# A change to a kernel

A Trainium2 kernel in raw Bass for eight cores. Each change is traced through the code before it is run; then its result is given, and at the end why.

## The inputs

From the reference program:

~~~python
D_MODEL = 1024
BATCH = 16
SEQ = 2048
DEPTH = 1
D_RNN = D_MODEL
H_R = 16
DH_R = D_RNN // H_R
RG_C = 8.0
CONV_W = 4
D_M = D_MODEL
H_M = 4
DH_M = D_M // H_M
CHUNK = 128
IN_SIZES = [D_RNN, D_RNN, D_M, D_M, D_M, H_M, H_M, D_MODEL, D_MODEL]
D_IN = sum(IN_SIZES)
EPS = 1e-6
def setup_inputs(seed: int = 0) -> dict:
    key = jax.random.key(seed)
    ks = jax.random.split(key, 24)
    L = DEPTH
    nrm = lambda k, shape, scale: jax.random.normal(k, shape, jnp.float32) * scale
    u = jax.random.uniform(ks[9], (L, D_RNN), jnp.float32, minval=0.9, maxval=0.999)
    s = u ** (1.0 / RG_C)
    rg_lambda = jnp.log(s) - jnp.log1p(-s)
    ml_b_f = jnp.broadcast_to(jnp.linspace(3.0, 6.0, H_M, dtype=jnp.float32), (L, H_M)) + nrm(ks[16], (L, H_M), 0.01)
    return {
        "x": nrm(ks[0], (BATCH, SEQ, D_MODEL), 1.0),
        "g_pre": 1.0 + nrm(ks[1], (L, D_MODEL), 0.05),
        "w_in": nrm(ks[2], (L, D_MODEL, D_IN), D_MODEL ** -0.5),
        "rg_conv_w": nrm(ks[3], (L, CONV_W, D_RNN), CONV_W ** -0.5),
        "rg_conv_b": nrm(ks[4], (L, D_RNN), 0.02),
        "rg_w_a": nrm(ks[5], (L, H_R, DH_R, DH_R), DH_R ** -0.5),
        "rg_b_a": nrm(ks[6], (L, D_RNN), 0.02),
        "rg_w_x": nrm(ks[7], (L, H_R, DH_R, DH_R), DH_R ** -0.5),
        "rg_b_x": nrm(ks[8], (L, D_RNN), 0.02),
        "rg_lambda": rg_lambda,
        "ml_conv_w": nrm(ks[10], (L, CONV_W, D_M), CONV_W ** -0.5),
        "ml_conv_b": nrm(ks[11], (L, D_M), 0.02),
        "ml_w_q": nrm(ks[12], (L, H_M, DH_M, DH_M), DH_M ** -0.5),
        "ml_w_k": nrm(ks[13], (L, H_M, DH_M, DH_M), DH_M ** -0.5),
        "ml_w_v": nrm(ks[14], (L, H_M, DH_M, DH_M), DH_M ** -0.5),
        "ml_b_i": nrm(ks[15], (L, H_M), 0.1),
        "ml_b_f": ml_b_f,
        "ml_norm_g": 1.0 + nrm(ks[17], (L, D_M), 0.05),
        "ml_skip": 1.0 + nrm(ks[18], (L, D_M), 0.05),
        "w_branch_r": nrm(ks[19], (L, D_RNN, D_MODEL), D_RNN ** -0.5),
        "w_branch_m": nrm(ks[20], (L, D_M, D_MODEL), D_M ** -0.5),
        "w_out": nrm(ks[21], (L, D_MODEL, D_MODEL), D_MODEL ** -0.5),
        "g_post": 1.0 + nrm(ks[22], (L, D_MODEL), 0.05),
    }
~~~

## The kernel

This version passes the check below. Parts that the changes do not touch are left out, as marked.

~~~python
import numpy as np
from contextlib import ExitStack
import concourse.bass as bass
import concourse.mybir as mybir
from concourse.bass_utils import run_bass_kernel_spmd
F32 = mybir.dt.float32
BF16 = mybir.dt.bfloat16
ALU = mybir.AluOpType
AF = mybir.ActivationFunctionType
D = 1024
KC = 8
T = 512
NSUB = 4
H = 4
EPS = 1e-6
NRING = 14
NYR = 14
NYM = 14
MATS = ("rx", "rz", "mx", "mz", "mo", "gr", "gm", "br", "bm", "wo")
PV_GPRE, PV_RCB, PV_RBA, PV_RBX, PV_LAM, PV_MCB, PV_MNG, PV_MSK = range(8)
PV_RCW = 8
PV_MCW = 12
NPV = 16
class Queue:
    def __init__(self, eng, ride):
        self.eng = eng
        self.ride = ride
        self.passed = {}
        self.held = None
    def wait_ge(self, sem, value):
        if value <= 0 or self.passed.get(sem.name, 0) >= value:
            return
        self.passed[sem.name] = value
        if self.held is not None:
            self.eng.wait_ge(*self.held)
        self.held = (sem, value)
        if not self.ride:
            self.stand()
    def stand(self):
        if self.held is not None:
            self.eng.wait_ge(*self.held)
            self.held = None
    def on(self, inst):
        if self.held is not None:
            inst._wait_ge(*self.held)
            self.held = None
        return inst
    def act(self, out, in_, func, **kw):
        if "accum_out" in kw:
            self.stand()
        return self.on(self.eng.activation(out, in_, func, **kw))
    def tt(self, out, a, b, op):
        return self.on(self.eng.tensor_tensor(out, a, b, op))
    def ts(self, out, a, s1, s2, op0, op1=None):
        if s2 is None:
            return self.on(self.eng.tensor_scalar(out, a, s1, None, op0))
        return self.on(self.eng.tensor_scalar(out, a, s1, s2, op0, op1))
    def stt(self, out, a, s, b, op0, op1):
        return self.on(self.eng.scalar_tensor_tensor(out, a, s, b, op0, op1))
    def scan(self, out, d0, d1, init, op0, op1):
        return self.on(self.eng.tensor_tensor_scan(out, d0, d1, init, op0, op1))
    def cp(self, out, in_):
        return self.on(self.eng.tensor_copy(out, in_))
    def memset(self, ap, val):
        return self.on(self.eng.memset(ap, val))
    def dma(self, out, in_, **kw):
        self.stand()
        return self.eng.dma_start(out=out, in_=in_, **kw)
def units_of(step, t, i, s):
    if step in ("MX", "MZ", "RX", "RZ"):
        return (step.lower(), 2 * i + s, 1)
    if step == "MO" and s == 0:
        return ("mo", 2 * i, 2)
    if step in ("GR", "GM", "BR", "BM"):
        return (step.lower(), i, 1)
    if step == "WO" and i % 2 == 0:
        return ("wo", 4 * s, 4)
    return None
def gap_steps(t, h, NT):
    gaps = [[] for _ in range(10)]
    if h == 3 and t < NT - 1:
        gaps[1] += [("GA", t + 1, 0, 0)]
    if t > 0:
        merge = [(k, t - 1, d, 0) for d in range(KC) for k in ("GM", "GR", "BM", "BR")]
        counts = ((2, 0, 2, 2, 2, 0, 0, 1, 1, 2), (2, 1, 1, 2, 1, 0, 0, 0, 0, 1),
                  (2, 1, 1, 2, 2, 0, 0, 0, 0, 1), (0, 1, 1, 1, 0, 0, 0, 0, 0, 0))
        done = sum(sum(c) for c in counts[:h])
        for gap, n in zip(gaps, counts[h]):
            for _ in range(n):
                gap.append(merge[done])
                done += 1
    if h in (1, 2) and t < NT - 1:
# ... lines 93 to 111 left out
        gaps[6] += [("MX", n, i, 1)]
        gaps[7] += [("RX", n, i, 0)]
        gaps[8] += [("RX", n, i, 1)]
    if h == 3 and t > 0:
        p = t - 1
        for s in range(NSUB):
            gaps[4 + s] += [("WO", p, s, 0), ("WO", p, s, 1), ("WM", p, s, 0)]
            gaps[5 + s] += [("WY", p, s, 0)]
    return gaps
def period(t, h, prev, gaps):
    if prev:
        yield ("E0", *prev, 0)
    yield ("CV", t, h, 0)
    if prev:
# ... lines 126 to 160 left out
    yield ("VV", t, h, 0)
    yield from gaps[3]
    yield ("MO", t, h, 0)
    yield ("KB", t, h, 1)
    yield ("VV", t, h, 1)
    yield ("RA", t, h, 0)
    yield from gaps[4]
    yield ("MO", t, h, 1)
    yield ("LC", t, h, 0)
    yield ("L0", t, h, 0)
    yield from gaps[5]
    for s in range(1, NSUB):
        yield ("LC", t, h, s)
        yield ("L0", t, h, s)
        yield ("L2", t, h, s - 1)
# ... lines 176 to 178 left out
    yield ("RS", t, h, 0)
    yield ("L2", t, h, 3)
    yield from gaps[9]
    if t == 0 and h < 3:
        yield ("QW", t, h + 1, 0)
def steps(NT):
    yield ("X1", 0, 0, 0)
    for s in range(NSUB):
        if s < NSUB - 1:
            yield ("X1", 0, 0, s + 1)
        yield ("X2", 0, 0, s)
        yield ("X3", 0, 0, s)
    yield ("DM", -1, 3, 0)
    yield ("DR", -1, 3, 0)
    yield ("GA", 0, 0, 0)
    yield ("MX", 0, 0, 0)
    yield ("MX", 0, 0, 1)
    yield ("GB", 0, 0, 0)
    yield ("RX", 0, 0, 0)
    yield ("GB", 0, 1, 0)
    yield ("RX", 0, 0, 1)
    yield ("GB", 0, 2, 0)
    prev = None
    for t in range(NT):
        for h in range(H):
            yield from period(t, h, prev, gap_steps(t, h, NT))
            prev = (t, h)
    p = NT - 1
    yield ("E0", *prev, 0)
    yield ("GM", p, 0, 0)
    yield ("RB", *prev, 0)
    yield ("E1", *prev, 0)
    yield ("EH", *prev, 0)
    yield ("RB", *prev, 1)
    yield ("RZ", *prev, 0)
    yield ("RY", *prev, 0)
    yield ("ET", *prev, 0)
    yield ("RZ", *prev, 1)
    yield ("RY", *prev, 1)
    yield ("GR", p, 0, 0)
    yield ("BM", p, 0, 0)
    yield ("BR", p, 0, 0)
    for d in range(1, KC):
        for k in ("GM", "GR", "BM", "BR"):
            yield (k, p, d, 0)
    for s in range(NSUB):
        yield ("WO", p, s, 0)
        if s > 0:
            yield ("WY", p, s - 1, 0)
        yield ("WO", p, s, 1)
        yield ("WM", p, s, 0)
    yield ("WY", p, 3, 0)
def build(NSEQ, S):
    NTILE = S // T
    NT = NSEQ * NTILE
    STEPS = list(steps(NT))
    nc = bass.Bass("TRN2", target_bir_lowering=False)
    es = ExitStack()
    def dram(name, shape, dt, kind):
        return nc.dram_tensor(name, list(shape), dt, kind=kind).ap()
    x_d = dram("x", [NSEQ * S, D], F32, "ExternalInput")
    wbig_d = dram("wbig", [40, 2, 128, KC, 128], F32, "ExternalInput")
    wqkv_d = dram("wqkv", [3, 128, 8, 256], F32, "ExternalInput")
    wgate_d = dram("wgate", [2, 128, 8, 128], F32, "ExternalInput")
# ... lines 243 to 248 left out
    out_d = dram("out", [NSEQ * S, D], F32, "ExternalOutput")
    wbf_d = dram("wbf", [40, 2, 128, KC, 128], BF16, "Internal")
    def sb(name, shape, dt=F32):
        return es.enter_context(nc.sbuf_tensor("s_" + name, list(shape), dt))
    ring = sb("ring", [128, NRING, KC, 128], BF16)
    xt = sb("xt", [128, 3, D])
# ... lines 255 to 274 left out
    wv = sb("wv", [128, 8, 256], BF16)
    wa = sb("wa", [128, 8, 128], BF16)
    wx = sb("wx", [128, 8, 128], BF16)
# ... lines 278 to 288 left out
    u32 = sb("u32", [128, 2, T])
# ... lines 290 to 305 left out
    c32 = sb("c32", [128, 2, T])
# ... lines 307 to 322 left out
    trm = sb("trm", [128, 2, T])
    y1 = sb("y1", [128, T])
    yT = sb("yT", [128, KC, T], BF16)
    obuf = sb("obuf", [128, D])
# ... lines 327 to 329 left out
    wqT = yT[:, 0:4, :].rearrange("p a (b c) -> p (a b) c", b=2)
    wkT = yT[:, 4:8, :].rearrange("p a (b c) -> p (a b) c", b=2)
    def gate_rows(t):
        if t == 0:
            return trm[0:4, 0, :], y1[0:4, :], trm[0:4, 1, :]
        return c32[0:4, 0, :], xs[0:4, :].bitcast(F32), c32[0:4, 1, :]
    wif32 = szm[:, 0, 0:64].rearrange("p (a b) -> p a b", b=8)
    ps = es.enter_context(nc.psum_tensor("ps", [128, 8, 512], F32))
    def bank(b):
        return ps[:, b, :]
    def bank_bf(b):
        return ps[:, b, :].bitcast(BF16)
    def sem(name):
        return es.enter_context(nc.semaphore(name))
    ld_const, ld_wif, ld_head0, ld_heads = [sem(n) for n in ("ld_const", "ld_wif", "ld_head0", "ld_heads")]
    ld_ring = [sem("ld_ring%d" % i) for i in range(NRING)]
    st_ring = [sem("st_ring%d" % i) for i in range(NRING)]
    ld_cast = [sem("ld_cast%d" % i) for i in range(NRING)]
    ld_gpost = sem("ld_gpost")
    ld_x = [sem("ld_x0"), sem("ld_x1"), sem("ld_x2"), sem("ld_x3")]
    ld_res = [sem("ld_res0"), sem("ld_res1"), sem("ld_res2")]
    st_out = [sem("st_out0"), sem("st_out1"), sem("st_out2")]
    pe_xT, pe_if, pe_gt, pe_rx, pe_ru, pe_rg, pe_rz = [
        sem(n) for n in ("pe_xT", "pe_if", "pe_gt", "pe_rx", "pe_ru", "pe_rg", "pe_rz")]
    pe_mx, pe_mc, pe_mz, pe_q, pe_qw, pe_kb, pe_vv, pe_mo = [
        sem(n) for n in ("pe_mx", "pe_mc", "pe_mz", "pe_q", "pe_qw", "pe_kb", "pe_vv", "pe_mo")]
    pe_dc, pe_p, pe_hT, pe_gr, pe_br, pe_gm, pe_bm, pe_wo = [
        sem(n) for n in ("pe_dc", "pe_p", "pe_hT", "pe_gr", "pe_br", "pe_gm", "pe_bm", "pe_wo")]
    a_pt, a_ss, a_xs, a_lf, a_ex, a_u, a_ti, a_a, a_sq, a_tz = [
        sem(n) for n in ("a_pt", "a_ss", "a_xs", "a_lf", "a_ex", "a_u", "a_ti", "a_a", "a_sq", "a_tz")]
    a_c, a_cb, a_mz, a_q, a_v, a_to, a_C, a_hn, a_tf, a_ss2 = [
        sem(n) for n in ("a_c", "a_cb", "a_mz", "a_q", "a_v", "a_to", "a_C", "a_hn", "a_tf", "a_ss2")]
    v_set, v_xnT, v_gst, v_g, v_gx, v_rh, v_wt, v_rxb, v_u, v_b, v_hs, v_hh, v_yr = [
        sem(n) for n in ("v_set", "v_xnT", "v_gst", "v_g", "v_gx", "v_rh", "v_wt", "v_rxb", "v_u", "v_b",
                         "v_hs", "v_hh", "v_yr")]
    v_mxb, v_qw, v_kb, v_wn, v_sm, v_C, v_hm, v_den, v_bn, v_mv, v_ep, v_nm, v_t1, v_ym = [
        sem(n) for n in ("v_mxb", "v_qw", "v_kb", "v_wn", "v_sm", "v_C", "v_hm", "v_den", "v_bn", "v_mv", "v_ep", "v_nm",
                         "v_t1", "v_ym")]
    v_y1, v_y2, v_yT, v_ob = [sem(n) for n in ("v_y1", "v_y2", "v_yT", "v_ob")]
    p_set, p_rstd, p_dgR, p_hoR, p_hiR, p_dgM, p_hoM, p_hiM, p_c0, p_h0, p_scm, p_rs, p_ms, p_m2, p_rs2, p_out, p_wif = [
        sem(n) for n in ("p_set", "p_rstd", "p_dgR", "p_hoR", "p_hiR", "p_dgM", "p_hoM", "p_hiM", "p_c0", "p_h0",
                         "p_scm", "p_rs", "p_ms", "p_m2", "p_rs2", "p_out", "p_wif")]
    ROUND = (0, 1, 2, 3, 6)
    BANK_L = (4, 7)
    BANK_DC = 5
    groups = []
    for st, t, i, s in STEPS:
# ... lines 377 to 422 left out
    BANK = {key: ROUND[k % 5] for k, (key, _) in enumerate(groups)}
    EMPTIED = {key: (groups[k - 5][1] if k >= 5 else []) for k, (key, _) in enumerate(groups)}
    def used_up(st, t, i, s):
        g = 4 * t + i
        n = 2 * g + s
        return {"MX": (pe_mx, n + 1), "MZ": (pe_mz, n + 1), "RX": (pe_rx, n + 1), "RZ": (pe_rz, n + 1),
                "MO": (pe_mo, 2 * g + 2), "GR": (pe_gr, 8 * t + i + 1), "GM": (pe_gm, 8 * t + i + 1),
                "BR": (pe_br, 8 * t + i + 1), "BM": (pe_bm, 8 * t + i + 1),
                "WO": (pe_wo, 8 * t + 2 * (i + 1) + s + 1)}[st]
    LAST_STEP = {(st, t, i, s): x for x, (st, t, i, s) in enumerate(STEPS)}
    SLOT, LOADED, LOADS_AT, STORES_AT, STORED, STORE_STEP = {}, {}, {}, {}, {}, {}
    pos, at = 0, -1
# ... lines 435 to 438 left out
    for x, (st, t, i, s) in enumerate(STEPS):
# ... lines 440 to 448 left out
        waits = [[] for _ in range(w)]
# ... lines 450 to 474 left out
        for k in range(w):
            where = when[k] + 4 if first and when[k] >= 0 else when[k]
            assert where < x
            LOADS_AT.setdefault((where, first), []).append((st, t, i, s, k, waits[k]))
    def slot_of(st, t, i, s):
        if st == "MO":
            s = 0
        elif st == "WO":
            i -= i % 2
        return SLOT[st, t, i, s]
    def loaded(st, t, i, s):
        if st == "MO":
            s = 0
        elif st == "WO":
            i -= i % 2
        return LOADED[st, t, i, s]
    def dsc(t, h, s):
        return dlt[:, t % 2, s * 4 + h:s * 4 + h + 1]
    def x_rows(k):
        if k < 4:
            return (xt[:, k, :] if k < 3 else obuf[:]), ld_x[k], 16
        return xt[:, 0, :], ld_x[0], 16 * (k - 2)
    def res_rows(k):
        t, s = divmod(k, 4)
        return ((1, 2 * t), (2, t), (0, t), (1, 2 * t + 1))[s]
    def yr_slot(t, c):
        return (KC * t + c) % NYR
    def ym_slot(t, c):
        return (KC * t + c) % NYM
    def tensor_program(eng):
        q = Queue(eng, True)
        def mm(out, lhsT, rhs, start, stop):
            return q.on(eng.matmul(out, lhsT, rhs, start=start, stop=stop))
        def empty_bank(*key):
            for sem_, value in EMPTIED[key]:
                q.wait_ge(sem_, value)
            return bank(BANK[key])
        def proj(out, st, t, i, s, rhs):
            q.wait_ge(*loaded(st, t, i, s))
            w = ring[:, slot_of(st, t, i, s)]
            for k in range(KC):
                inst = mm(out, w[:, k, :], rhs(k), k == 0, k == KC - 1)
            return inst
        for st, t, i, s in STEPS:
# ... lines 519 to 523 left out
            def xn(k, t=t):
                return xnT[:, t % 3, k, :]
            if st == "X3":
                q.wait_ge(v_set, 1)
                q.wait_ge(a_xs, 4 * t + s + 1)
                empty_bank("xT", t, s)
                b = bank_bf(BANK["xT", t, s])
# ... lines 531 to 560 left out
                    inst = mm(b, dgM[:, s, jj, :], mxb[:, s, jj:jj + T], jj == 0, jj == 3)
                inst.then_inc(pe_mc, 1)
            elif st == "MZ":
                proj(empty_bank("mz", n), st, t, i, s, xn).then_inc(pe_mz, 1)
            elif st == "QW":
                q.wait_ge(ld_head0, 80)
                q.wait_ge(ld_heads, 80 if i > 0 else 0)
                for e in range(2):
                    b = empty_bank("qw", 2 * g + e)
                    for kc in range(2):
                        inst = mm(b[:, 0:256], wqT[:, i * 2 + kc, e * 128:(e + 1) * 128], wkT[:, i * 2 + kc, :],
                                  kc == 0, kc == 1)
                    inst.then_inc(pe_qw, 1)
# ... lines 574 to 677 left out
    def scalar_program(eng):
# ... lines 679 to 683 left out
        for st, t, i, s in STEPS:
# ... lines 685 to 744 left out
            elif st == "MO":
                q.wait_ge(pe_mo, n + 1)
                q.wait_ge(v_bn, 4 * g)
                q.act(to_[:, 2 * s:2 * s + 2, :].rearrange("p a b -> p (a b)"), bank(BANK["mo", n]), AF.Tanh,
                      scale=0.5).then_inc(a_to, 1)
            elif st == "LC":
                par = s % 2
# ... lines 752 to 759 left out
                q.wait_ge(v_wt, 2 * t + 2)
                q.act(Cbf[:, par, :, 0:257], Cst[:, hc, :, 0:257], AF.Copy, scale=dsc(t, i, s)).then_inc(a_C, 1)
            elif st == "EH":
                q.wait_ge(v_nm, g + 1)
                q.wait_ge(pe_hT, g)
                for s2 in range(NSUB):
                    q.act(hn[:, s2, :], to_[:, s2, :], AF.Identity, bias=nmr[:, s2:s2 + 1],
                          scale=rs4[:, s2:s2 + 1]).then_inc(a_hn, 1)
            elif st == "RC":
                q.wait_ge(pe_ru, n + 1)
                q.wait_ge(pe_rg, 2 * (n - 1))
                q.act(ubf[:, s, :], bank(BANK["ru", n]), AF.Identity, bias=pv[:, PV_RCB, c:c + 1]).then_inc(a_u, 1)
                q.wait_ge(v_b, n - 1)
                q.act(u32[:, s, :], bank(BANK["ru", n]), AF.Identity, bias=pv[:, PV_RCB, c:c + 1]).then_inc(a_u, 1)
            elif st == "RG":
                q.wait_ge(pe_rg, 2 * n + 1)
                q.act(tr[:, s, :], bank(BANK["ra", n]), AF.Tanh, bias=hba[:, c:c + 1], scale=0.5).then_inc(a_ti, 1)
                q.wait_ge(pe_rg, 2 * n + 2)
                q.wait_ge(v_yr, n - 1)
                q.act(ti[:, s, :], bank(BANK["ri", n]), AF.Tanh, bias=hbx[:, c:c + 1], scale=0.5).then_inc(a_ti, 1)
            elif st == "RE":
                q.wait_ge(a_ti, 2 * n + 1)
                q.wait_ge(v_hs, 2 * n - 3)
                q.act(a_t[:, s, :], tr[:, s, :], AF.Exp, bias=cvh[:, c:c + 1], scale=cvh[:, c:c + 1]).then_inc(a_a, 1)
                q.act(a2s[:, s, :], tr[:, s, :], AF.Exp, bias=cv1[:, c:c + 1], scale=cv1[:, c:c + 1]).then_inc(a_a, 1)
            elif st == "RS":
                for p in range(2):
                    q.wait_ge(a_a, 2 * (2 * g + p) + 2)
                    q.act(a2s[:, p, :], a2s[:, p, :], AF.Sqrt, bias=1.0, scale=-1.0).then_inc(a_sq, 1)
            elif st == "RZ":
                q.wait_ge(pe_rz, n + 1)
                q.wait_ge(v_yr, n - 1)
                q.act(tz[:, s, :], bank(BANK["rz", n]), AF.Tanh, scale=0.5).then_inc(a_tz, 1)
            elif st == "GM":
                q.wait_ge(pe_gm, 8 * t + i + 1)
                q.wait_ge(pe_gt, 2)
                q.wait_ge(v_y1, 8 * t + i)
                q.act(trm[:, 0, :], bank(BANK["gm", t, i]), AF.Tanh, scale=0.5).then_inc(a_tf, 1)
            elif st == "GR":
                q.wait_ge(pe_gr, 8 * t + i + 1)
                q.wait_ge(v_yT, 8 * t + i)
                q.act(trm[:, 1, :], bank(BANK["gr", t, i]), AF.Tanh, scale=0.5).then_inc(a_tf, 1)
            elif st == "WO":
                m = 8 * t + 2 * i + s
                q.wait_ge(pe_wo, m + 1)
                q.wait_ge(p_m2, 2 * (4 * t + i - 1))
                q.wait_ge(a_ss2, m)
                q.act(junk[:], bank(BANK["wo", t, i, s]), AF.Square,
                      accum_out=ss2[:, i % 2, s:s + 1]).then_inc(a_ss2, 1)
    def vector_program(eng):
        q = Queue(eng, True)
        q.wait_ge(ld_const, 64)
        q.cp(ident[:], ident32[:]).then_inc(v_set, 1)
        for c in range(4):
# ... lines 814 to 821 left out
        for st, t, i, s in STEPS:
# ... lines 823 to 828 left out
            if st == "X3":
                q.wait_ge(pe_xT, 4 * t + s + 1)
                q.wait_ge(pe_gr, 8 * (t - 2))
                q.tt(xnT[:, t % 3, :, s * 128:(s + 1) * 128], bank_bf(BANK["xT", t, s]).rearrange("p (k t) -> p k t", k=KC),
                     pv[:, PV_GPRE, :].unsqueeze(2).to_broadcast([128, KC, 128]), ALU.mult).then_inc(v_xnT, 1)
            elif st == "GB" and i == 0:
                if tl == 0:
# ... lines 836 to 847 left out
                q.cp(Bc[:], g_B[:, T - 1:T]).then_inc(v_g, 1)
                q.tt(g_A, g_A, g_B, ALU.subtract).then_inc(v_g, 1)
            elif st == "GB" and i == 1:
                q.wait_ge(v_g, 8 * t + 3)
# ... lines 852 to 925 left out
            elif st == "E0":
# ... lines 927 to 930 left out
                q.wait_ge(v_mv, 4 * g + 4)
                q.stt(epsv[:], epsv[:], 4.0 * EPS, mv[:, :, 1], ALU.mult, ALU.add).then_inc(v_ep, 1)
            elif st == "E1":
                q.wait_ge(p_rs, g + 1)
                q.wait_ge(a_hn, 4 * g)
                q.stt(nmr[:], mv[:, :, 0], -1.0, rs4[:], ALU.mult, ALU.mult).then_inc(v_nm, 1)
            elif st == "ET":
                b = bank_bf(BANK["hT", g])
                for e in range(2):
                    m = 2 * g + e
                    ce = 2 * i + e
                    q.wait_ge(pe_hT, g + 1)
                    q.wait_ge(p_scm, m + 1)
                    q.stt(scm[:, e, :], b[:, e * 512:(e + 1) * 512], pv[:, PV_MNG, ce:ce + 1], scm[:, e, :],
                          ALU.mult, ALU.add).then_inc(v_t1, 1)
                    q.wait_ge(v_t1, m + 1)
                    q.wait_ge(a_mz, m + 1)
                    q.wait_ge(pe_bm, 8 * ((8 * t + ce - NYM) // 8) + 8)
                    q.tt(ymT[:, ym_slot(t, ce), :], scm[:, e, :], szm[:, e, :], ALU.mult).then_inc(v_ym, 1)
            elif st == "RA":
                for p in range(2):
                    m = 2 * g + p
                    q.wait_ge(a_ti, 2 * m + 2)
                    q.wait_ge(a_u, 2 * m + 2)
                    q.stt(u32[:, p, :], ti[:, p, :], 1.0, u32[:, p, :], ALU.add, ALU.mult).then_inc(v_u, 1)
            elif st == "RB":
                q.wait_ge(a_sq, n + 1)
                q.wait_ge(v_u, n + 1)
                q.tt(a2s[:, s, :], a2s[:, s, :], u32[:, s, :], ALU.mult).then_inc(v_b, 1)
                q.wait_ge(v_b, n + 1)
                q.wait_ge(a_a, 2 * n + 2)
                if tl == 0:
# ... lines 963 to 965 left out
                q.wait_ge(v_yr, n - 1)
                q.scan(ti[:, s, :], a_t[:, s, :], a2s[:, s, :], hst[:, c:c + 1], ALU.mult, ALU.add).then_inc(v_hs, 1)
                q.wait_ge(v_hs, 2 * n + 1)
                q.cp(hst[:, c:c + 1], ti[:, s, T - 1:T]).then_inc(v_hs, 1)
            elif st == "RY":
                q.wait_ge(a_tz, n + 1)
                q.wait_ge(v_hs, 2 * n + 2)
                q.stt(ti[:, s, :], bank(BANK["rz", n]), 0.25, ti[:, s, :], ALU.mult, ALU.mult).then_inc(v_hh, 1)
                q.wait_ge(v_hh, n + 1)
                q.wait_ge(pe_br, 8 * ((8 * t + c - NYR) // 8) + 8)
                q.stt(yrT[:, yr_slot(t, c), :], tz[:, s, :], 1.0, ti[:, s, :], ALU.add, ALU.mult).then_inc(v_yr, 1)
            elif st == "BM":
                m = 8 * t + i
                q.wait_ge(pe_bm, m + 1)
                q.wait_ge(a_tf, 16 * t + 2 * i + 1)
                q.wait_ge(v_yT, m)
                q.stt(y1[:], trm[:, 0, :], 1.0, bank(BANK["bm", t, i]), ALU.add, ALU.mult).then_inc(v_y1, 1)
            elif st == "BR":
                m = 8 * t + i
                q.wait_ge(pe_br, m + 1)
                q.wait_ge(a_tf, 16 * t + 2 * i + 2)
                q.stt(trm[:, 1, :], trm[:, 1, :], 1.0, bank(BANK["br", t, i]), ALU.add, ALU.mult).then_inc(v_y2, 1)
                q.wait_ge(v_y1, m + 1)
                q.wait_ge(v_y2, m + 1)
                q.wait_ge(pe_wo, 8 * t)
                q.tt(yT[:, i, :], y1[:], trm[:, 1, :], ALU.add).then_inc(v_yT, 1)
            elif st == "WY":
                k = 4 * t + i
                osl = i % 2
                q.wait_ge(ld_gpost, 16)
                q.wait_ge(p_rs2, k + 1)
                q.wait_ge(p_out, k)
                for hf in range(2):
                    q.stt(obuf[:, hf * 512:(hf + 1) * 512], bank(BANK["wo", t, i, hf]), rs2[:, osl:osl + 1],
                          gpost_bc[:, hf * 512:(hf + 1) * 512], ALU.mult, ALU.mult).then_inc(v_ob, 1)
    def gpsimd_program(eng):
        q = Queue(eng, True)
        def first_weights(st, t, i, s, k, waits):
            kind, c, w = units_of(st, t, i, s)
            for sem_, value in waits:
                q.wait_ge(sem_, value)
            slot = SLOT[st, t, i, s]
            pair, half = divmod(c + k, 2)
            q.dma(ring[:, slot + k], wbig_d[4 * MATS.index(kind) + pair, half],
                  max_dma_last_dim=4096).then_inc(ld_cast[slot], 16)
        q.memset(wif[:], 0.0).then_inc(p_set, 1)
        q.memset(ones4[:], 1.0)
        q.memset(one1[:], 1.0)
        q.memset(neghalf[:], -0.5)
        q.memset(hst[:], 0.0).then_inc(p_h0, 1)
        q.memset(wva[:], 0.0).then_inc(p_set, 1)
        ahead = LOADS_AT[-1, True]
        q.wait_ge(p_set, 2)
        for x, (st, t, i, s) in enumerate(STEPS):
            g = 4 * t + i
            seq, tl = divmod(t, NTILE)
            for ld in LOADS_AT.get((x, True), []):
                first_weights(*ld)
            if st == "X1":
                k = 4 * t + s
                q.wait_ge(a_ss, k + 1)
                q.ts(ms[:, s:s + 1], ss[:, s:s + 1], 1.0 / D, EPS, ALU.mult, ALU.add).then_inc(p_ms, 1)
                q.wait_ge(p_ms, k + 1)
                q.wait_ge(a_xs, k - 3)
                q.tt(rstd[:, s:s + 1], ms[:, s:s + 1], neghalf[:, 0:1], ALU.pow).then_inc(p_rstd, 1)
                if k == 0:
                    q.wait_ge(ld_x[1], 16)
                if k < 2:
                    for ld in ahead[2 * k:2 * k + 2]:
                        first_weights(*ld)
                elif k == 2:
                    q.wait_ge(p_set, 1)
                    q.wait_ge(ld_wif, 16)
                    q.cp(wif[:, :, 0:4], wif32[:, :, 0:4]).then_inc(p_wif, 1)
                    q.cp(wif[:, :, 32:36], wif32[:, :, 4:8]).then_inc(p_wif, 1)
                elif k == 3:
                    small = ((wqT, wqkv_d[0]), (wkT, wqkv_d[1]), (wv[:], wqkv_d[2]), (wa[:], wgate_d[0]),
                             (wx[:], wgate_d[1]))
                    for dst, src in small:
                        q.dma(dst[:, 0:2], src[:, 0:2]).then_inc(ld_head0, 16)
                    for ld in ahead[4:10]:
                        first_weights(*ld)
                    for dst, src in small:
                        q.dma(dst[:, 2:8], src[:, 2:8], max_dma_last_dim=4096).then_inc(ld_heads, 16)
                    for ld in ahead[10:]:
                        first_weights(*ld)
            elif st in ("DM", "DR"):
                buf, hist, dg, row0 = (mxb, hisM, dgM, PV_MCW) if st == "DM" else (rxb, hisR, dgR, PV_RCW)
                v_in, pec, p_ho, p_hi, p_dg = ((v_mxb, pe_mc, p_hoM, p_hiM, p_dgM) if st == "DM" else
                                               (v_rxb, pe_ru, p_hoR, p_hiR, p_dgR))
                if g >= 0:
# ... lines 1057 to 1060 left out
                if gn == 4 * NT:
                    continue
                q.wait_ge(ld_const, 64)
                for e in range(2):
                    q.wait_ge(pec, 2 * gn + e - 1)
                    if (gn // 4) % NTILE == 0:
                        q.memset(buf[:, e, 0:3], 0.0).then_inc(p_hi, 1)
                    else:
                        q.wait_ge(p_ho, 2 * (gn - 4) + e + 1)
                        q.cp(buf[:, e, 0:3], hist[:, 2 * (gn % 4) + e, :]).then_inc(p_hi, 1)
                q.wait_ge(v_set, 1)
                for e in range(2):
                    for jj in range(4):
                        inst = q.ts(dg[:, e, jj, :], ident[:], pv[:, row0 + jj, 2 * (gn % 4) + e:2 * (gn % 4) + e + 1],
                                    0.0, ALU.mult, ALU.add)
                    inst.then_inc(p_dg, 1)
                if st == "DM" and (gn // 4) % NTILE == 0:
                    q.wait_ge(v_C, 2 * (4 * (gn - 4) + 4))
                    q.wait_ge(a_C, 4 * (gn - 4) + 4)
                    q.memset(Cst[:, gn % 4, :, :], 0.0).then_inc(p_c0, 1)
            elif st == "SC":
                for e in range(2):
                    m = 2 * g + e
                    ce = 2 * i + e
                    q.wait_ge(a_c, m + 1)
                    q.wait_ge(v_ym, m - 1)
                    q.ts(scm[:, e, :], c32[:, e, :], pv[:, PV_MSK, ce:ce + 1], 0.0, ALU.mult, ALU.add).then_inc(p_scm, 1)
            elif st == "E0":
                q.wait_ge(v_ep, 2 * g + 2)
                q.wait_ge(v_nm, g)
                q.wait_ge(a_hn, 4 * g)
                q.tt(rs4[:], epsv[:], neghalf[:], ALU.pow).then_inc(p_rs, 1)
            elif st == "RY" and i == 3 and s == 1 and tl == NTILE - 1 and t < NT - 1:
                q.wait_ge(v_hs, 2 * (2 * g + s) + 2)
                q.memset(hst[:], 0.0).then_inc(p_h0, 1)
            elif st == "WM":
                k = 4 * t + i
                osl = i % 2
                q.wait_ge(a_ss2, 2 * k + 2)
                q.tt(ms2[:, osl:osl + 1], ss2[:, osl, 0:1], ss2[:, osl, 1:2], ALU.add).then_inc(p_m2, 1)
                q.wait_ge(p_m2, 2 * k + 1)
                q.ts(ms2[:, osl:osl + 1], ms2[:, osl:osl + 1], 1.0 / D, 4.0 * EPS, ALU.mult, ALU.add).then_inc(p_m2, 1)
                q.wait_ge(p_m2, 2 * k + 2)
                q.wait_ge(v_ob, 2 * k - 2)
                q.tt(rs2[:, osl:osl + 1], ms2[:, osl:osl + 1], neghalf[:, 0:1], ALU.pow).then_inc(p_rs2, 1)
            elif st == "WY":
                k = 4 * t + i
                q.wait_ge(v_ob, 2 * k + 2)
                b, used = res_rows(k)
                q.wait_ge(ld_res[b], 16 * (used + 1))
                q.tt(xt[:, b, :], obuf[:], xt[:, b, :], ALU.add).then_inc(p_out, 1)
    def sync_program(eng):
        q = Queue(eng, False)
        def rows(t, s):
            seq, tl = divmod(t, NTILE)
            r0 = seq * S + tl * T + s * 128
            return slice(r0, r0 + 128)
        def weights(st, t, i, s, k, waits):
            kind, c, w = units_of(st, t, i, s)
            for sem_, value in waits:
                q.wait_ge(sem_, value)
            slot = SLOT[st, t, i, s]
            pair, half = divmod(c + k, 2)
            q.dma(ring[:, slot + k], wbf_d[4 * MATS.index(kind) + pair, half]).then_inc(ld_ring[slot], 16)
        def keep_weights(st, t, i, s):
            kind, c, w = units_of(st, t, i, s)
            slot = SLOT[st, t, i, s]
            q.wait_ge(*LOADED[st, t, i, s])
            for k in range(w):
                pair, half = divmod(c + k, 2)
                q.dma(wbf_d[4 * MATS.index(kind) + pair, half], ring[:, slot + k]).then_inc(st_ring[slot + k], 16)
        def input_rows(k):
            if k < 4 * NT:
                if k >= 4:
                    q.wait_ge(a_xs, k)
                if k >= 8 and k % 4 == 0:
                    q.wait_ge(st_out[0], 16 * (k // 4 - 2))
                xin, ld, value = x_rows(k)
                q.dma(xin, x_d[rows(k // 4, k % 4), :]).then_inc(ld, 16)
        def residual_rows(k):
            if k < 4 * NT:
                b, used = res_rows(k)
                q.wait_ge(a_xs, min(4 * (k // 4 + 3), 4 * NT) if b == 0 else 4)
                q.wait_ge(st_out[b], 16 * used)
                q.dma(xt[:, b, :], x_d[rows(k // 4, k % 4), :]).then_inc(ld_res[b], 16)
        def store_rows(k):
            b = res_rows(k)[0]
            q.wait_ge(p_out, k + 1)
            q.dma(out_d[rows(k // 4, k % 4), :], xt[:, b, :]).then_inc(st_out[b], 16)
        store_at, reload_at = {}, {}
        for x, (st, t, i, s) in enumerate(STEPS):
            if st == "WY":
                store_at.setdefault(min(x + 2, len(STEPS) - 1), []).append(4 * t + i)
                if i != 2:
                    reload_at.setdefault(min(x + 4, len(STEPS) - 1), []).append(4 * t + (3, 5, 0, 4)[i])
                elif t == NT - 2:
                    reload_at.setdefault(min(x + 4, len(STEPS) - 1), []).append(4 * t + 6)
            elif st == "MZ" and i == 3 and s == 1 and t > 0:
                reload_at.setdefault(x, []).append(4 * (t - 1) + 2)
        for dst, src in ((ident32[:], cid_d), (pv[:], pvec_d), (bif[:], bif_d), (maskT[:], cmask_d)):
            q.dma(dst, src).then_inc(ld_const, 16)
        for k in range(4):
            input_rows(k)
        q.dma(wif32, wif_d).then_inc(ld_wif, 16)
        for x, (st, t, i, s) in enumerate(STEPS):
            if st == "X2" and (s < 3 or t == 0) and 4 * t + s >= 3:
                input_rows(4 * t + s + 1)
            elif st == "MZ" and i == 0 and s == 1 and t > 0:
                input_rows(4 * (t + 1))
            elif st == "QW" and i == 0:
                q.dma(gpost_bc[:], gpost_d.partition_broadcast(128)).then_inc(ld_gpost, 16)
            elif st == "QW" and i == 1:
                residual_rows(0)
                residual_rows(1)
            if x in STORES_AT:
                keep_weights(*STORES_AT[x])
            for k in store_at.get(x, []):
                store_rows(k)
            for k in reload_at.get(x, []):
                residual_rows(k)
            for ld in LOADS_AT.get((x, False), []):
                weights(*ld)
        for k in range(NRING):
            q.wait_ge(st_ring[k], 16 * nstore[k])
        q.wait_ge(st_out[0], 16 * NT)
        q.wait_ge(st_out[1], 16 * 2 * NT)
        q.wait_ge(st_out[2], 16 * NT)
    block = es.enter_context(nc.Block())
    @block.tensor
    def _(e):
        tensor_program(e)
    @block.scalar
    def _(e):
        scalar_program(e)
    @block.vector
    def _(e):
        vector_program(e)
    @block.gpsimd
    def _(e):
        gpsimd_program(e)
    @block.sync
    def _(e):
        sync_program(e)
    es.close()
    return nc
def prep_weights(inp):
# ... lines 1207 to 1221 left out
    for n in ("ml_w_q", "ml_w_k", "ml_w_v"):
        W = np.asarray(inp[n][0], f)
        if n != "ml_w_v":
            W = W.transpose(0, 2, 1)
# ... lines 1226 to 1228 left out
    for n in ("rg_w_a", "rg_w_x"):
        W = np.asarray(inp[n][0], f)
        G = np.zeros((128, 8, 128), f)
# ... lines 1232 to 1248 left out
_NC_CACHE = {}
def kernel(**inputs):
    x = np.asarray(inputs["x"], np.float32)
    B, S, _ = x.shape
# ... lines 1253 to 1264 left out
    res = run_bass_kernel_spmd(nc, in_maps, core_ids=list(range(ncores)))
# ... lines 1266 to 1268 left out
~~~

## The check

Each version is built for the chip and then run in the instruction-level simulator with its race detector on. The run must end, and the outputs must be finite and agree with the reference within bounds. A version can fail by a data race, a semaphore race, a deadlock, NaN or inf, wrong values, a read of memory that it has not written, or a refusal by the build. The simulator fills memory that was never written with NaN and refuses most reads of bytes that still belong to an earlier tile.

## Change 1, to the kernel above

~~~diff
--- before.py
+++ after.py
@@ -83,7 +83,7 @@
     if t > 0:
         merge = [(k, t - 1, d, 0) for d in range(KC) for k in ("GM", "GR", "BM", "BR")]
         counts = ((2, 0, 2, 2, 2, 0, 0, 1, 1, 2), (2, 1, 1, 2, 1, 0, 0, 0, 0, 1),
-                  (2, 1, 1, 2, 2, 0, 0, 0, 0, 1), (0, 1, 1, 1, 0, 0, 0, 0, 0, 0))
+                  (2, 1, 1, 2, 2, 0, 0, 0, 0, 2), (0, 1, 1, 0, 0, 0, 0, 0, 0, 0))
         done = sum(sum(c) for c in counts[:h])
         for gap, n in zip(gaps, counts[h]):
             for _ in range(n):
@@ -115,8 +115,9 @@
     if h == 3 and t > 0:
         p = t - 1
         for s in range(NSUB):
-            gaps[4 + s] += [("WO", p, s, 0), ("WO", p, s, 1), ("WM", p, s, 0)]
-            gaps[5 + s] += [("WY", p, s, 0)]
+            at = (3, 4, 6, 7)[s]
+            gaps[at] += [("WO", p, s, 0), ("WO", p, s, 1), ("WM", p, s, 0)]
+            gaps[at + 1] += [("WY", p, s, 0)]
     return gaps
 def period(t, h, prev, gaps):
     if prev:
@@ -164,9 +165,9 @@
     yield ("KB", t, h, 1)
     yield ("VV", t, h, 1)
     yield ("RA", t, h, 0)
+    yield ("LC", t, h, 0)
     yield from gaps[4]
     yield ("MO", t, h, 1)
-    yield ("LC", t, h, 0)
     yield ("L0", t, h, 0)
     yield from gaps[5]
     for s in range(1, NSUB):
@@ -182,13 +183,13 @@
     if t == 0 and h < 3:
         yield ("QW", t, h + 1, 0)
 def steps(NT):
+    yield ("DM", -1, 3, 0)
     yield ("X1", 0, 0, 0)
     for s in range(NSUB):
         if s < NSUB - 1:
             yield ("X1", 0, 0, s + 1)
         yield ("X2", 0, 0, s)
         yield ("X3", 0, 0, s)
-    yield ("DM", -1, 3, 0)
     yield ("DR", -1, 3, 0)
     yield ("GA", 0, 0, 0)
     yield ("MX", 0, 0, 0)
@@ -208,19 +209,25 @@
     yield ("GM", p, 0, 0)
     yield ("RB", *prev, 0)
     yield ("E1", *prev, 0)
+    yield ("RZ", *prev, 0)
+    yield ("GR", p, 0, 0)
+    yield ("RY", *prev, 0)
     yield ("EH", *prev, 0)
+    yield ("GM", p, 1, 0)
+    yield ("GR", p, 1, 0)
+    yield ("ET", *prev, 0)
     yield ("RB", *prev, 1)
-    yield ("RZ", *prev, 0)
-    yield ("RY", *prev, 0)
-    yield ("ET", *prev, 0)
     yield ("RZ", *prev, 1)
     yield ("RY", *prev, 1)
-    yield ("GR", p, 0, 0)
     yield ("BM", p, 0, 0)
+    yield ("GM", p, 2, 0)
     yield ("BR", p, 0, 0)
-    for d in range(1, KC):
+    yield ("BM", p, 1, 0)
+    yield ("BR", p, 1, 0)
+    for d in range(2, KC):
         for k in ("GM", "GR", "BM", "BR"):
-            yield (k, p, d, 0)
+            if (k, d) != ("GM", 2):
+                yield (k, p, d, 0)
     for s in range(NSUB):
         yield ("WO", p, s, 0)
         if s > 0:
@@ -341,14 +348,14 @@
         return ps[:, b, :].bitcast(BF16)
     def sem(name):
         return es.enter_context(nc.semaphore(name))
-    ld_const, ld_wif, ld_head0, ld_heads = [sem(n) for n in ("ld_const", "ld_wif", "ld_head0", "ld_heads")]
+    ld_const, ld_wif, ld_head0, ld_head1, ld_heads = [sem(n) for n in ("ld_const", "ld_wif", "ld_head0", "ld_head1", "ld_heads")]
     ld_ring = [sem("ld_ring%d" % i) for i in range(NRING)]
     st_ring = [sem("st_ring%d" % i) for i in range(NRING)]
     ld_cast = [sem("ld_cast%d" % i) for i in range(NRING)]
     ld_gpost = sem("ld_gpost")
     ld_x = [sem("ld_x0"), sem("ld_x1"), sem("ld_x2"), sem("ld_x3")]
-    ld_res = [sem("ld_res0"), sem("ld_res1"), sem("ld_res2")]
-    st_out = [sem("st_out0"), sem("st_out1"), sem("st_out2")]
+    ld_res = [sem("ld_res0"), sem("ld_res1"), sem("ld_res2"), sem("ld_res3")]
+    st_out = [sem("st_out0"), sem("st_out1"), sem("st_out2"), sem("st_out3")]
     pe_xT, pe_if, pe_gt, pe_rx, pe_ru, pe_rg, pe_rz = [
         sem(n) for n in ("pe_xT", "pe_if", "pe_gt", "pe_rx", "pe_ru", "pe_rg", "pe_rz")]
     pe_mx, pe_mc, pe_mz, pe_q, pe_qw, pe_kb, pe_vv, pe_mo = [
@@ -365,7 +372,7 @@
     v_mxb, v_qw, v_kb, v_wn, v_sm, v_C, v_hm, v_den, v_bn, v_mv, v_ep, v_nm, v_t1, v_ym = [
         sem(n) for n in ("v_mxb", "v_qw", "v_kb", "v_wn", "v_sm", "v_C", "v_hm", "v_den", "v_bn", "v_mv", "v_ep", "v_nm",
                          "v_t1", "v_ym")]
-    v_y1, v_y2, v_yT, v_ob = [sem(n) for n in ("v_y1", "v_y2", "v_yT", "v_ob")]
+    v_y1, v_y2, v_yT, v_ob, v_res = [sem(n) for n in ("v_y1", "v_y2", "v_yT", "v_ob", "v_res")]
     p_set, p_rstd, p_dgR, p_hoR, p_hiR, p_dgM, p_hoM, p_hiM, p_c0, p_h0, p_scm, p_rs, p_ms, p_m2, p_rs2, p_out, p_wif = [
         sem(n) for n in ("p_set", "p_rstd", "p_dgR", "p_hoR", "p_hiR", "p_dgM", "p_hoM", "p_hiM", "p_c0", "p_h0",
                          "p_scm", "p_rs", "p_ms", "p_m2", "p_rs2", "p_out", "p_wif")]
@@ -491,12 +498,18 @@
     def dsc(t, h, s):
         return dlt[:, t % 2, s * 4 + h:s * 4 + h + 1]
     def x_rows(k):
-        if k < 4:
-            return (xt[:, k, :] if k < 3 else obuf[:]), ld_x[k], 16
-        return xt[:, 0, :], ld_x[0], 16 * (k - 2)
+        if k < 8:
+            return (xt[:, k % 4, :] if k % 4 < 3 else obuf[:]), ld_x[k % 4], 16 * (k // 4 + 1)
+        return xt[:, 0, :], ld_x[0], 16 * (k - 5)
     def res_rows(k):
+        if k == 4 * NT - 1:
+            return 3, 0
         t, s = divmod(k, 4)
         return ((1, 2 * t), (2, t), (0, t), (1, 2 * t + 1))[s]
+    def res_buf(b):
+        return xt[:, b, :] if b < 3 else u32[:].rearrange("p a b -> p (a b)")
+    def gates_of(t, i):
+        return c32 if t == NT - 1 and i % 2 == 1 else trm
     def yr_slot(t, c):
         return (KC * t + c) % NYR
     def ym_slot(t, c):
@@ -564,7 +577,8 @@
                 proj(empty_bank("mz", n), st, t, i, s, xn).then_inc(pe_mz, 1)
             elif st == "QW":
                 q.wait_ge(ld_head0, 80)
-                q.wait_ge(ld_heads, 80 if i > 0 else 0)
+                q.wait_ge(ld_head1, 80 if i > 0 else 0)
+                q.wait_ge(ld_heads, 80 if i > 1 else 0)
                 for e in range(2):
                     b = empty_bank("qw", 2 * g + e)
                     for kc in range(2):
@@ -793,12 +807,16 @@
             elif st == "GM":
                 q.wait_ge(pe_gm, 8 * t + i + 1)
                 q.wait_ge(pe_gt, 2)
-                q.wait_ge(v_y1, 8 * t + i)
-                q.act(trm[:, 0, :], bank(BANK["gm", t, i]), AF.Tanh, scale=0.5).then_inc(a_tf, 1)
+                if t < NT - 1:
+                    q.wait_ge(v_y1, 8 * t + i)
+                else:
+                    q.wait_ge(p_scm, 8 * NT)
+                    q.wait_ge(v_y1, 8 * t + i - 1)
+                q.act(gates_of(t, i)[:, 0, :], bank(BANK["gm", t, i]), AF.Tanh, scale=0.5).then_inc(a_tf, 1)
             elif st == "GR":
                 q.wait_ge(pe_gr, 8 * t + i + 1)
-                q.wait_ge(v_yT, 8 * t + i)
-                q.act(trm[:, 1, :], bank(BANK["gr", t, i]), AF.Tanh, scale=0.5).then_inc(a_tf, 1)
+                q.wait_ge(v_yT, 8 * t + i if t < NT - 1 else 8 * t + i - 1)
+                q.act(gates_of(t, i)[:, 1, :], bank(BANK["gr", t, i]), AF.Tanh, scale=0.5).then_inc(a_tf, 1)
             elif st == "WO":
                 m = 8 * t + 2 * i + s
                 q.wait_ge(pe_wo, m + 1)
@@ -979,25 +997,33 @@
                 q.wait_ge(pe_bm, m + 1)
                 q.wait_ge(a_tf, 16 * t + 2 * i + 1)
                 q.wait_ge(v_yT, m)
-                q.stt(y1[:], trm[:, 0, :], 1.0, bank(BANK["bm", t, i]), ALU.add, ALU.mult).then_inc(v_y1, 1)
+                q.stt(y1[:], gates_of(t, i)[:, 0, :], 1.0, bank(BANK["bm", t, i]), ALU.add, ALU.mult).then_inc(v_y1, 1)
             elif st == "BR":
                 m = 8 * t + i
                 q.wait_ge(pe_br, m + 1)
                 q.wait_ge(a_tf, 16 * t + 2 * i + 2)
-                q.stt(trm[:, 1, :], trm[:, 1, :], 1.0, bank(BANK["br", t, i]), ALU.add, ALU.mult).then_inc(v_y2, 1)
+                gr = gates_of(t, i)[:, 1, :]
+                q.stt(gr, gr, 1.0, bank(BANK["br", t, i]), ALU.add, ALU.mult).then_inc(v_y2, 1)
                 q.wait_ge(v_y1, m + 1)
                 q.wait_ge(v_y2, m + 1)
                 q.wait_ge(pe_wo, 8 * t)
-                q.tt(yT[:, i, :], y1[:], trm[:, 1, :], ALU.add).then_inc(v_yT, 1)
+                q.tt(yT[:, i, :], y1[:], gr, ALU.add).then_inc(v_yT, 1)
             elif st == "WY":
                 k = 4 * t + i
                 osl = i % 2
                 q.wait_ge(ld_gpost, 16)
                 q.wait_ge(p_rs2, k + 1)
-                q.wait_ge(p_out, k)
+                q.wait_ge(p_out, min(k, 4 * NT - 4))
                 for hf in range(2):
+                    q.wait_ge(v_res, 2 * (k - 4 * NT + 4) - 1 + hf if k > 4 * NT - 4 else 0)
                     q.stt(obuf[:, hf * 512:(hf + 1) * 512], bank(BANK["wo", t, i, hf]), rs2[:, osl:osl + 1],
                           gpost_bc[:, hf * 512:(hf + 1) * 512], ALU.mult, ALU.mult).then_inc(v_ob, 1)
+                    if t == NT - 1:
+                        b, used = res_rows(k)
+                        res = res_buf(b)[:, hf * 512:(hf + 1) * 512]
+                        q.wait_ge(ld_res[b], 16 * (used + 1))
+                        q.wait_ge(v_ob, 2 * k + hf + 1)
+                        q.tt(res, obuf[:, hf * 512:(hf + 1) * 512], res, ALU.add).then_inc(v_res, 1)
     def gpsimd_program(eng):
         q = Queue(eng, True)
         def first_weights(st, t, i, s, k, waits):
@@ -1015,6 +1041,7 @@
         q.memset(hst[:], 0.0).then_inc(p_h0, 1)
         q.memset(wva[:], 0.0).then_inc(p_set, 1)
         ahead = LOADS_AT[-1, True]
+        small = ((wqT, wqkv_d[0]), (wkT, wqkv_d[1]), (wv[:], wqkv_d[2]), (wa[:], wgate_d[0]), (wx[:], wgate_d[1]))
         q.wait_ge(p_set, 2)
         for x, (st, t, i, s) in enumerate(STEPS):
             g = 4 * t + i
@@ -1039,15 +1066,9 @@
                     q.cp(wif[:, :, 0:4], wif32[:, :, 0:4]).then_inc(p_wif, 1)
                     q.cp(wif[:, :, 32:36], wif32[:, :, 4:8]).then_inc(p_wif, 1)
                 elif k == 3:
-                    small = ((wqT, wqkv_d[0]), (wkT, wqkv_d[1]), (wv[:], wqkv_d[2]), (wa[:], wgate_d[0]),
-                             (wx[:], wgate_d[1]))
                     for dst, src in small:
                         q.dma(dst[:, 0:2], src[:, 0:2]).then_inc(ld_head0, 16)
                     for ld in ahead[4:10]:
-                        first_weights(*ld)
-                    for dst, src in small:
-                        q.dma(dst[:, 2:8], src[:, 2:8], max_dma_last_dim=4096).then_inc(ld_heads, 16)
-                    for ld in ahead[10:]:
                         first_weights(*ld)
             elif st in ("DM", "DR"):
                 buf, hist, dg, row0 = (mxb, hisM, dgM, PV_MCW) if st == "DM" else (rxb, hisR, dgR, PV_RCW)
@@ -1078,6 +1099,14 @@
                     q.wait_ge(v_C, 2 * (4 * (gn - 4) + 4))
                     q.wait_ge(a_C, 4 * (gn - 4) + 4)
                     q.memset(Cst[:, gn % 4, :, :], 0.0).then_inc(p_c0, 1)
+                if st == "DR" and gn == 0:
+                    for ld in ahead[10:]:
+                        first_weights(*ld)
+                    for dst, src in small:
+                        q.dma(dst[:, 2:4], src[:, 2:4]).then_inc(ld_head1, 16)
+                elif st == "DM" and gn == 1:
+                    for dst, src in small:
+                        q.dma(dst[:, 4:8], src[:, 4:8], max_dma_last_dim=4096).then_inc(ld_heads, 16)
             elif st == "SC":
                 for e in range(2):
                     m = 2 * g + e
@@ -1103,7 +1132,7 @@
                 q.wait_ge(p_m2, 2 * k + 2)
                 q.wait_ge(v_ob, 2 * k - 2)
                 q.tt(rs2[:, osl:osl + 1], ms2[:, osl:osl + 1], neghalf[:, 0:1], ALU.pow).then_inc(p_rs2, 1)
-            elif st == "WY":
+            elif st == "WY" and t < NT - 1:
                 k = 4 * t + i
                 q.wait_ge(v_ob, 2 * k + 2)
                 b, used = res_rows(k)
@@ -1132,7 +1161,7 @@
         def input_rows(k):
             if k < 4 * NT:
                 if k >= 4:
-                    q.wait_ge(a_xs, k)
+                    q.wait_ge(a_xs, k if k >= 8 else k - 3)
                 if k >= 8 and k % 4 == 0:
                     q.wait_ge(st_out[0], 16 * (k // 4 - 2))
                 xin, ld, value = x_rows(k)
@@ -1140,36 +1169,49 @@
         def residual_rows(k):
             if k < 4 * NT:
                 b, used = res_rows(k)
-                q.wait_ge(a_xs, min(4 * (k // 4 + 3), 4 * NT) if b == 0 else 4)
+                q.wait_ge(a_xs, min(4 * (k // 4 + 3), 4 * NT) if b == 0 else 8)
+                q.wait_ge(v_b, 8 * NT if b == 3 else 0)
                 q.wait_ge(st_out[b], 16 * used)
-                q.dma(xt[:, b, :], x_d[rows(k // 4, k % 4), :]).then_inc(ld_res[b], 16)
+                q.dma(res_buf(b), x_d[rows(k // 4, k % 4), :]).then_inc(ld_res[b], 16)
         def store_rows(k):
             b = res_rows(k)[0]
+            if k >= 4 * NT - 4:
+                for hf in range(2):
+                    q.wait_ge(v_res, 2 * (k - 4 * NT + 4) + hf + 1)
+                    q.dma(out_d[rows(k // 4, k % 4), hf * 512:(hf + 1) * 512],
+                          res_buf(b)[:, hf * 512:(hf + 1) * 512]).then_inc(st_out[b], 16)
+                return
             q.wait_ge(p_out, k + 1)
             q.dma(out_d[rows(k // 4, k % 4), :], xt[:, b, :]).then_inc(st_out[b], 16)
         store_at, reload_at = {}, {}
         for x, (st, t, i, s) in enumerate(STEPS):
             if st == "WY":
                 store_at.setdefault(min(x + 2, len(STEPS) - 1), []).append(4 * t + i)
-                if i != 2:
+                if i != 2 and (t, i) != (NT - 1, 0):
                     reload_at.setdefault(min(x + 4, len(STEPS) - 1), []).append(4 * t + (3, 5, 0, 4)[i])
                 elif t == NT - 2:
                     reload_at.setdefault(min(x + 4, len(STEPS) - 1), []).append(4 * t + 6)
+            elif st == "GM" and t == NT - 1 and i == 3:
+                reload_at.setdefault(x, []).append(4 * NT - 1)
             elif st == "MZ" and i == 3 and s == 1 and t > 0:
                 reload_at.setdefault(x, []).append(4 * (t - 1) + 2)
+        input_rows(0)
         for dst, src in ((ident32[:], cid_d), (pv[:], pvec_d), (bif[:], bif_d), (maskT[:], cmask_d)):
             q.dma(dst, src).then_inc(ld_const, 16)
-        for k in range(4):
+        for k in range(1, 4):
             input_rows(k)
         q.dma(wif32, wif_d).then_inc(ld_wif, 16)
         for x, (st, t, i, s) in enumerate(STEPS):
-            if st == "X2" and (s < 3 or t == 0) and 4 * t + s >= 3:
+            if st == "X2" and s < 3 and t > 1:
                 input_rows(4 * t + s + 1)
+            elif st == "MZ" and t == 0 and i < 2 and s == 1:
+                input_rows(4 + 2 * i)
+                input_rows(5 + 2 * i)
             elif st == "MZ" and i == 0 and s == 1 and t > 0:
                 input_rows(4 * (t + 1))
-            elif st == "QW" and i == 0:
+            elif st == "MZ" and t == 0 and i == 2 and s == 1:
                 q.dma(gpost_bc[:], gpost_d.partition_broadcast(128)).then_inc(ld_gpost, 16)
-            elif st == "QW" and i == 1:
+            elif st == "MZ" and t == 0 and i == 3 and s == 1:
                 residual_rows(0)
                 residual_rows(1)
             if x in STORES_AT:
@@ -1182,9 +1224,10 @@
                 weights(*ld)
         for k in range(NRING):
             q.wait_ge(st_ring[k], 16 * nstore[k])
-        q.wait_ge(st_out[0], 16 * NT)
+        q.wait_ge(st_out[0], 16 * (NT + 1))
         q.wait_ge(st_out[1], 16 * 2 * NT)
-        q.wait_ge(st_out[2], 16 * NT)
+        q.wait_ge(st_out[2], 16 * (NT + 1))
+        q.wait_ge(st_out[3], 32)
     block = es.enter_context(nc.Block())
     @block.tensor
     def _(e):
~~~

### Trace

1. Hunks in order, without judgement.
- `gap_steps`: one merge step moves from `counts[3]` to `counts[2]`; WO/WM go to gaps 3, 4, 6, 7 and WY one gap later.
- `period`: LC(0) moves ahead of gap 4 and MO(1).
- `steps`: the first DM moves to the front; the tail reorders RZ, GR, RY, EH, ET, GM, BM, BR.
- Semaphores: `ld_head1`, a fourth `ld_res` and `st_out`, `v_res`.
- `x_rows`, `res_rows`, `res_buf`, `gates_of`: xt 0..2 and obuf take input rows 4..7; u32 takes the last residual; c32 becomes a second gate buffer in the last tile.
- QW: heads split over three semaphores.
- ACT GM/GR and Vector BM/BR: gate buffers and looser waits in the last tile.
- Vector WY: adds the residual itself in the last tile.
- GpSimd: DMA placement changes; WY is skipped in the last tile.
- Sync: load places, half stores, final counts.

2. Merge counts. The new rows sum to 12, 8, 10 and 2, total 32 = 8 × 4. In h=3 the last two are in gaps 1 and 2, before the first WO in gap 3. Every BR of tile p therefore precedes WO(p,0) in step order.

3. Can WO in gap 3 starve the five ROUND banks? Number WO(0,0) k and WO(0,1) k+1. MO(0), KB(1), VV(1) follow; at one group each (the group list is left out) they take k+2 to k+4. LC takes no ROUND bank. Gap 4 holds WY(0) before WO(1,0), since the s=0 trip appends its WY first. WO(1,0), k+5, then waits for WY(0), which needs `p_rs2` from WM in gap 3 and earlier Vector steps. No wait points forward. The later pairs, gaps 6 to 8, likewise place each WY before the next WO.

4. First DM at the front. On GpSimd it has gn=0: `q.wait_ge(ld_const, 64)`, `v_set` 1, then memsets and the diagonal `ts`. `pec` waits are -1 and 0; the v_C and a_C waits are negative. `v_set` comes from Vector's opening `q.cp(ident...)`, which needs only ld_const. Sync sends x row 0, then the constants, without waiting. Nothing there needs GpSimd, so the start cannot lock.

5. Early weights. `ahead[0:10]` still go out at X1; `ahead[10:]` at DR, step 13, before `ld_head1`. The MX and RX steps come after DR. Their PE waits on `loaded(...)` are unchanged, and the DR step of GpSimd depends on nothing from MX.

6. Heads. Blocks 0:2 are head 0, 2:4 head 1, 4:8 heads 2 and 3. Each group has five DMAs × 16 = 80. QW(1) waits `ld_head1`, issued at DR; QW(2) waits `ld_heads`, issued at DM with gn=1. QW(h+1) ends period h on the PE, ahead of that head's readers of wv, wa and wx; a left-out wait on `ld_heads` for those would only be stronger. No reader reaches unwritten weights.

7. Input rows. k=4: xt[0], `ld_x[0]` 32, after `a_xs` ≥ 1; k=7: obuf, `ld_x[3]` 32, after a_xs ≥ 4. Each wait covers the X2 that read the buffer's old row. k=8: value 16·(8−5)=48, after a_xs 8; k=9: 64. The X2 trigger now needs t>1, so rows 9..11 come from tile 2 and rows 4..7 only from MZ(0,0,1) and MZ(0,1,1). No row is loaded twice or skipped.

8. Does anything touch xt[1], xt[2] or obuf while rows 5..7 are needed? `residual_rows(0)` and (1) wait a_xs ≥ 8. The first obuf write is WY(0,0) in tile 1; X3(1,3) on Vector waited pe_xT 8, which needs PE's wait on a_xs 8. Closed. Sync's a_xs 8 wait sits at MZ(0,3,1); the tile-1 X steps appear to be in h=1,2 of tile 0, though those lines are left out.

9. Residual counts. Buffer 1: 2(NT−1) single stores plus two halves = 2NT. Buffers 0 and 2: NT−1 plus 2 = NT+1. Buffer 3: 2 halves, 32. The final Sync waits match all four. Row 4NT−4 waits `st_out[1]` 16·(2NT−2), every earlier store there. Two half stores share a semaphore only at the end, where the full sum alone is awaited.

10. u32 as residual. The DMA waits `v_b` ≥ 8·NT, the count after the last RB, which is the last reader. It is issued at GM(NT−1,3), after RB(prev,1) in step order. Its shape is 2 × 512 = 1024 fp32, equal to D. Row 4NT−1 is no longer reloaded by WY(NT−1,0), since that case is excluded.

11. Last-tile WY. With k0 = 4NT−4, p_out is awaited at k0, its final value now. For k0+1 the halves wait v_res 1 and 2, the adds that read those halves of obuf. The add waits `v_ob` 2k+hf+1, so the same-engine read follows completion, as the Trainium skill's VectorE page requires. `ld_res[b]` precedes the add; Sync waits v_res 2(k−k0)+hf+1 before each half store.

12. Gate buffers. GM(p,0) now waits v_y1 8t−1, yet it writes trm[0], last read by BM(p−1,7), which makes count 8t. Is that a race? ACT passed WO(NT−2,3,1) earlier, waiting `pe_wo` 8t. WO consumes yT 0..7, whose last write (v_yT 8t) itself waits `v_y1` m+1 = 8t. PE's WO wait is left out, but yT is its operand and the old order relied on it too. The missing count is covered through pe_wo, and GR(p,0) likewise.

13. Later trips. GM(p,2) waits v_y1 8t+1: BM0 has read trm[0]. GM(p,3) waits 8t+2: BM1 has read c32[0]. GR(p,2) and GR(p,3) wait v_yT 8t+1 and 8t+2. ACT order is GM0, GR0, GM1, GR1, GM2, GR2, GM3…, so the a_tf counts 16t+2i+1 and +2 still name the right event. c32's first gate write follows `p_scm` 8NT; SC(15 of the last group) needs only the preceding group's v_ym, so no cycle forms.

14. Tail banks. Groups run GM0, RZ0, GR0, GM1, GR1, hT, RZ1, BM0, GM2, BR0, BM1, BR1 (hT's place is partly unseen). RZ1 needs RZ0 emptied by RY0, earlier on Vector; BM0 needs GR0's tanh; BM1 needs hT's ET or a neighbour; BR1 needs RZ1's RY1. GM1 and GR1 tanhs need only tile NT−2. All point backwards. BM1 waits v_yT 8t+1, so y1 is not overwritten before BR0's add.

15. Weighing. No count, bank or buffer shows a fault. The riskiest new access is GM(p,0) into trm with a wait one short, closed by ACT's `q.wait_ge(pe_wo, m + 1)` together with `q.wait_ge(v_y1, m + 1)` ahead of the yT add. Doubt remains over left-out steps that read c32 or fix the place of the MZ and X steps. The forecast is a pass.

Verdict before the run: it passes the check (chance of passing: 79 in 100).

### Result

The version passed the check. It also gave the right result on a Trainium2 chip.

## Why change 1 passed

A near version failed with a semaphore race:

~~~text
SemaphoreRace: PE (I-311) waits for semaphore $103 ld_heads >= 80, which can be met by Pool (I-15601) (incremented it to 16), Pool (I-15602) (incremented it to 32), Pool (I-15603) (incremented it to 48), Pool (I-15604) (incremented it to 64), Pool (I-15605) (incremented it to 80) and also by Pool (I-15636) (incremented it to 96), Pool (I-15637) (incremented it to 112), Pool (I-15638) (incremented it to 128), Pool (I-15639) (incremented it to 144), Pool (I-15640) (incremented it to 160): on hardware the wait may pass after either.
~~~

From that version to this one:

~~~diff
--- before.py
+++ after.py
@@ -349,5 +349,5 @@
     def sem(name):
         return es.enter_context(nc.semaphore(name))
-    ld_const, ld_wif, ld_head0, ld_heads = [sem(n) for n in ("ld_const", "ld_wif", "ld_head0", "ld_heads")]
+    ld_const, ld_wif, ld_head0, ld_head1, ld_heads = [sem(n) for n in ("ld_const", "ld_wif", "ld_head0", "ld_head1", "ld_heads")]
     ld_ring = [sem("ld_ring%d" % i) for i in range(NRING)]
     st_ring = [sem("st_ring%d" % i) for i in range(NRING)]
@@ -578,5 +578,6 @@
             elif st == "QW":
                 q.wait_ge(ld_head0, 80)
-                q.wait_ge(ld_heads, (0, 80, 160, 160)[i])
+                q.wait_ge(ld_head1, 80 if i > 0 else 0)
+                q.wait_ge(ld_heads, 80 if i > 1 else 0)
                 for e in range(2):
                     b = empty_bank("qw", 2 * g + e)
@@ -1103,5 +1104,5 @@
                         first_weights(*ld)
                     for dst, src in small:
-                        q.dma(dst[:, 2:4], src[:, 2:4]).then_inc(ld_heads, 16)
+                        q.dma(dst[:, 2:4], src[:, 2:4]).then_inc(ld_head1, 16)
                 elif st == "DM" and gn == 1:
                     for dst, src in small:
~~~

The weight heads are the easiest place to break. Three groups of five DMAs load them. Here each has its own semaphore: `ld_head0` for blocks 0:2, `ld_head1` for 2:4, `ld_heads` for 4:8. Each ends at 5 × 16 = 80, and QW waits 80 on each one that its head needs, so only one group can meet each wait.

In the near version blocks 2:4 and 4:8 both incremented `ld_heads`, and QW waited `(0, 80, 160, 160)[i]`. The message shows PE (I-311) waiting for `ld_heads >= 80`, which Pool (I-15601) to (I-15605) can meet and also (I-15636) to (I-15640), which counted 96 to 160. That wait is likely QW(1). Nothing orders the second group's completions after the first group's or after the wait. Issue order on the Pool queue does not help: the Trainium skill's DMA page says a wait can pass on a later transfer's completions when two in flight share a semaphore. QW(1) could then read blocks 2:4 before they land; that harm was not run on a chip.

The deciding rule comes from the message and that page: a group that is awaited on its own needs its own semaphore, unless the later group's increments are ordered after that wait or after the awaited group's increments. The starting kernel had one group of `dst[:, 2:8]` on `ld_heads`, which protected it. The other risk, GM(p,0)'s shorter wait into `trm`, is closed by `q.wait_ge(pe_wo, m + 1)` and the `v_y1` wait before the yT add, given that PE's WO, whose wait is left out, waits for yT.

The trace in hindsight. The forecast was right. Step 6 decided the heads: it matched five DMAs × 16 = 80 on each group, but never asked what a shared semaphore would do. Step 12 closed the `trm` gate.

Step 14 is false in "GM1 and GR1 tanhs need only tile NT−2": in the last tile GM also waits `p_scm` 8·NT, which includes that tile's own last group. Step 13 is false in "SC(15 of the last group)": the last group is 4·NT−1, which is 15 only for NT = 4. Its "needs only the preceding group's v_ym" also leaves out SC's `q.wait_ge(a_c, m + 1)`. Step 4 has the order wrong in "v_set 1, then memsets": the memsets of `buf[:, e, 0:3]` come before `q.wait_ge(v_set, 1)`, which does not change its conclusion.

Steps 3, 8, 12 and 14 leaned on left-out group, bank or step lines. The pass settles, for the simulator, the doubts over c32's readers and the places of MZ and X; the chip gave the right result.

To carry over. When one DMA load is split into groups issued at different points, check that each group whose partial arrival is awaited has its own semaphore, or that the later group's increments are ordered after the wait or after the earlier group's increments, since otherwise they can meet a wait meant for the earlier one.
